# A change to a kernel

A Trainium2 kernel in raw Bass. Each change is traced through the code before it is run; then its result is given, and at the end why.

## The inputs

From the reference program:

~~~python
D_MODEL = 1024
BATCH = 1
SEQ = 1024
DEPTH = 1
CHUNK = 64
PLE_DIM = 256
EPS = 1e-6
A_HEADS = 4
A_DK = 128
A_DV = 128
A_WIDTH = A_HEADS * A_DV
B_HEADS = 8
B_HD = 64
B_WIDTH = B_HEADS * B_HD
B_LEFT_CHUNKS = 8
B_BAND = (B_LEFT_CHUNKS + 1) * CHUNK
MAX_REL = 128
N_REL = 2 * MAX_REL + 1
D_FF = ((8 * D_MODEL // 3 + 255) // 256) * 256
IN_SIZES = (A_HEADS * A_DK, A_HEADS * A_DK, A_WIDTH, A_WIDTH,
            B_WIDTH, B_WIDTH, B_WIDTH,
            D_MODEL, D_MODEL)
D_IN = sum(IN_SIZES)
DEPTH_2 = 2
N_A = max(1, DEPTH_2 // 2)
N_B = DEPTH_2 - N_A
D_RNN = 1280
RNN_BLOCKS = 10
RNN_BW = D_RNN // RNN_BLOCKS
CONV_WIDTH = 4
LRU_C = 8.0
N_HEADS = 8
QK_NOPE = 128
QK_ROPE = 64
V_DIM = 128
KV_RANK = 256
Q_RANK = 384
ROPE_THETA = 10000.0
Q_BLOCK = 128
ATTN_SCALE = (QK_NOPE + QK_ROPE) ** -0.5
_drawn_inputs = setup_inputs
def setup_inputs(seed=0):
    out = dict(first_inputs(seed))
    for name, value in second_inputs(seed + 1).items():
        if name != "x":
            out[name + "_2"] = value
    return out
def setup_inputs(seed=0):
    import zlib
    import numpy as np
    out = dict(_drawn_inputs(seed))
    spreads = {}
    factors = {'norm_mix_g': 6.799,
     'hgrn_onorm_g': 8.0,
     'attn_qnorm_g': 8.0,
     'attn_knorm_g': 8.0,
     'attn_rel_bias': 6.69,
     'norm_ffn_g': 6.873,
     'norm_ple_g': 8.0,
     'norm_a_2': 6.205,
     'b_rg_2': 8.0,
     'b_ig_2': 8.0,
     'norm_kv_2': 8.0,
     'kv_norm_2': 8.0,
     'norm_b_2': 8.0,
     'q_norm_2': 8.0,
     'final_norm_2': 2.838}
    for name, (base, spread) in spreads.items():
        noise = np.random.default_rng([zlib.crc32(name.encode()), seed]).standard_normal(out[name].shape)
        drawn = base * np.exp(spread * noise) if base else spread * noise
        out[name] = __import__('jax').numpy.asarray(drawn.astype(out[name].dtype))
    for name, factor in factors.items():
        out[name] = (out[name] * factor).astype(out[name].dtype)
    return out
~~~

## The kernel

This version passes the check below. Parts that the changes do not touch are left out, as marked.

~~~python
import numpy as np
from contextlib import ExitStack
import concourse.bass as bass
from concourse import mybir
F32 = mybir.dt.float32
F32R = mybir.dt.float32r
ACT = mybir.ActivationFunctionType
ALU = mybir.AluOpType
AX = mybir.AxisListType
P = 128
D = 1024
S = 1024
HALF = 512
EPS = 1e-6
DC = D // P
A_HEADS = 4
HEADS_B = 8
HD_B = 64
D_FF = 2816
FF_GROUPS = (8, 8, 6)
# ... lines 21 to 25 left out
LEVELS = (64, 32, 16, 8, 4, 2, 1)
NT = S // P
G_MIX, G_FFN, G_PLE, G_A, G_KV, G_B, G_FIN = 0, 8, 16, 24, 32, 40, 48
# ... lines 29 to 41 left out
STAGE = {}
_u = _t = 0
for _name, _n, _T, _C in STREAM:
    STAGE[_name] = (_u, _t, _n, _T, _C)
# ... lines 46 to 51 left out
    H, r = n // 8, n % 8
# ... lines 53 to 57 left out
CG = GH * P
# ... lines 59 to 73 left out
def source_of(u):
    for stage in ("za0", "za1"):
        u0, _, n, _, _ = STAGE[stage]
        if u0 <= u < u0 + n:
            return ZA_SOURCE[ZA_ORDER[(u - u0) // 2]] + GH * int(stage[2]) + (u - u0) % 2
    for stage in GATE_FIRST:
        u0, _, n, _, _ = STAGE[stage]
        if u0 <= u < u0 + n:
            return 12 + gate_unit(stage, u - u0)
    if FF_UNIT <= u < FF_UNIT + 2 * FF:
        return u + 8 * ff_group((u - FF_UNIT) // 2)[0]
    for g in range(3):
        u0, _, n, _, _ = STAGE[f"dn{g}"]
        if u0 <= u < u0 + n:
            return FF_UNIT + 2 * sum(FF_GROUPS[:g + 1]) + 8 * g + u - u0
    for stage, first in (("zqk", 0), ("zv", 8)):
        u0, _, n, _, _ = STAGE[stage]
        if u0 <= u < u0 + n:
            return first + u - u0
    return u
BAND_UNITS = 8
FF = D_FF // P
FF_UNIT = STAGE["gu"][0]
# ... lines 97 to 100 left out
FF_ORDER += [(n, p) for n in range(2, FF) for p in PRODUCTS]
PRODUCT_INDEX = {item: k for k, item in enumerate(FF_ORDER)}
def product_index(n, p):
    return PRODUCT_INDEX[n, p]
# ... lines 105 to 111 stand in the diff
    return 4 * ((g + s + 1) % 2) + q
def block_before(b):
    return max((e for e in range(b) if BLOCK_PLACE[e] == BLOCK_PLACE[b]), default=None)
def block_freed(b):
    e = block_before(b)
    return product_index(FF - 1, (5, 3, 6)[BLOCK_PLACE[b]]) if e is None else down_index(e // 7, e % 7, 3)
def block_is_late(b):
    e = block_before(b)
# ... lines 120 to 126 stand in the diff
    g = 0 if m < 8 else 1 if m < 16 else 2
    return g, m - 8 * g
def half_of(h):
    return slice(h * HALF, (h + 1) * HALF)
def items_of(eng, n, body, start=0):
    first = start // 2
# ... lines 133 to 146 left out
def await_at_least(eng, semaphore, count):
    if not isinstance(count, int) or count > 0:
        eng.wait_ge(semaphore, count)
def fused_kernel(nc, a):
    ctx = ExitStack()
    with ctx:
        def sem(name):
            return ctx.enter_context(nc.semaphore(name))
        BASE = (nc.sbuf_base + 31) // 32 * 32
        REG = 32768
        def at(name, shape, off, dt=F32):
            return nc.alloc_sbuf_tensor_at(name, shape, dt, offset=BASE + off)
# ... lines 159 to 164 left out
        MISC = RING + 24576
        rstd = at("rstd", [P, S], MISC)
        sq = at("squares", [P, 2, S], MISC + 4096)
        acc = at("square_sum", [P, S], MISC + 12288)
# ... lines 169 to 174 left out
        def V(c, n=1):
            return vec[:, c:c + n]
# ... lines 177 to 179 left out
        def full(name, region, dt=F32, kib=0, chunks=8):
            return at(name, [P, chunks, S], R(region, kib), dt)
        def f32(t):
            return t.bitcast(F32)
# ... lines 184 to 219 left out
        x2 = full("x_mid", 2)
# ... lines 221 to 229 left out
        gate_sq, first_copy, up_late = sq[:, 0], sq[:, 1, 0:HALF], sq[:, 1, HALF:S]
        up_early = acc[:, 0:HALF]
        act_raw = full("act_raw", 0)
        block_places = [[at(f"act_block{k}_{part}", [P, 4, HALF], R(r, kib + 8 * i), F32R) for i, part in enumerate(("high", "low"))]
                        for k, (r, kib) in enumerate(((1, 0), (1, 16), (3, 0)))]
        act_corner = at("act_corner", [P, 4, HALF], R(3, 16))
        units_early, units_late = at("down_units_early", [P, 2, 1024], R(3, 24)), at("down_units_late", [P, 4, 1024], R(4, 16))
        row_sums, row_changes = at("down_row_sums", [P, 4, HALF], R(4, 0)), at("down_row_changes", [P, 4, HALF], R(4, 8))
# ... lines 238 to 244 stand in the diff
        yH, yL = full("rnn_y_high", 2, F32R, 0, RB), full("rnn_y_low", 3, F32R, 8, RB)
        conv = at("rnn_conv", [P, S], MISC + 4096)
        convH, convL = at("rnn_conv_high", [P, S], MISC + 8192, F32R), at("rnn_conv_low", [P, S], R(4, 16), F32R)
# ... lines 248 to 250 left out
        w_riH, w_riL = [at(f"rnn_gate_weights_{n}", [P, 2 * P], R(4, k), F32R) for n, k in (("high", 30), ("low", 31))]
        x4 = full("x_late", 0)
        h5H, h5L = full("h_kv_high", 1, F32R), full("h_kv_low", 4, F32R)
# ... lines 254 to 285 left out
        s_h = sem("chunk_high")
        s_l = sem("chunk_low")
# ... lines 288 to 294 left out
        s_bsq, s_bsum, s_bln, s_brstd, s_bn = [sem(f"head_norm_{n}") for n in ("square", "sum", "ln", "rstd", "done")]
        s_vT, s_vt = sem("v_transposed"), sem("v_by_token")
        s_bconst, s_bias, s_biased = sem("band_constants"), sem("bias_masked"), sem("band_scores_biased")
        s_hg, s_ha, s_hp, s_hk, s_hscan = sem("hgrn_gate_silu"), sem("hgrn_softplus"), sem("hgrn_logf"), sem("hgrn_k"), sem("hgrn_scan")
        s_lD, s_lE, s_lQ, s_lS, s_lP = [sem(f"level_{n}") for n in ("difference", "decay", "qk", "scores", "placed")]
        s_hm, s_hclear = sem("level_masks_loaded"), sem("hgrn_attn_cleared")
        s_eb, s_qe, s_kb, s_ke, s_kd = [sem(f"state_{n}") for n in ("exp_b", "q", "k_difference", "exp_k", "k")]
        s_iT, s_iTe = sem("values_transposed"), sem("values_by_token")
        s_hT, s_hTe = sem("keys_transposed"), sem("keys_by_token")
        s_hU, s_hst, s_hO, s_hOe = sem("state_update"), sem("state_new"), sem("hgrn_o"), sem("hgrn_o_read")
        s_h2, s_hn, s_hrstd, s_hw = sem("o_squared"), sem("o_summed"), sem("o_rstd"), sem("o_normed")
        s_hout, s_oh, s_ol = sem("o_gated"), sem("branch_high"), sem("branch_low")
        s_gin = [sem(f"gates_in{j}") for j in range(2)]
# ... lines 308 to 315 stand in the diff
        s_ri, s_sg, s_ix, s_a, s_T, s_rs, s_rw = [sem(f"rnn_{n}") for n in ("products", "sigmoid", "ix", "a", "tanh", "sqrt", "chain")]
        s_yg, s_yh, s_yl = sem("rnn_y"), sem("rnn_y_high"), sem("rnn_y_low")
        s_xs5, s_xld5, s_cconst = sem("x_spilled_2"), sem("x_reloaded_2"), sem("mla_constants")
        s_c2, s_cs, s_crstd, s_cw, s_cwh, s_cwl = [sem(f"latent_{n}") for n in ("square", "sum", "rstd", "chain", "high", "low")]
# ... lines 320 to 322 left out
        s_krH, s_krL, s_qrH, s_qrL = [sem(f"{n}_rope_{part}") for n in "kq" for part in ("high", "low")]
        s_qnH = sem("nope_high")
        s_y7h, s_y7l = sem("mla_y_high"), sem("mla_y_low")
        class Continued:
            def __init__(self, semaphore, start):
                self.semaphore, self.start = semaphore, start
            def at(self, count):
                return self.semaphore, self.start + count
        weight_sum, weight_low = Continued(s_lD, 28), Continued(s_kb, 4)
        weight_high, copied = Continued(s_lE, 28), Continued(s_hOe, 16)
        product_done, result_read, result_scaled = Continued(s_hO, 16), Continued(s_lP, 36), Continued(s_lQ, 28)
        result_sum = Continued(s_hw, 8)
# ... lines 335 to 341 stand in the diff
        last_squares, last_sums = Continued(s_first_high, 1), Continued(s_first_low, 1)
        block = ctx.enter_context(nc.Block())
        def base(stage):
            u0, t0, n, T, C = STAGE[stage]
            return u0, t0, n * T, MM_PER_UNIT // (2 * T)
        def mm_count(stage, item, h):
            u0, _, _, inc = base(stage)
# ... lines 349 to 384 left out
        def down_unit(m):
            return w_staged[:, m] if m < 2 else units_early[:, m - 2] if m < 4 else units_late[:, m - 4]
        def down_unit_loaded(g, m):
            if m < 2:
# ... lines 389 to 395 stand in the diff
                return (row_sums if p == 5 else row_changes)[:, q, 0:width]
            first = 0 if p in (1, 7) else width
            return down_unit(q if p in (1, 2, 3) else q + 4)[:, first:first + width]
        def down_slot(g, s, q):
            place = slice(q % 2 * HALF, q % 2 * HALF + DOWN_CHUNKS[g] * P)
            return [w[:, q // 2, place] for w in (w_high, w_low)]
        def act_block(g, second, late):
            kh = DOWN_CHUNKS[g]
            return act_raw[:, second * kh:(second + 1) * kh, half_of(late)]
        def corner_block_of(g):
            return act_corner[:, 0:DOWN_CHUNKS[g]]
        def block_source(b):
            g, p = b // 7, DOWN_STEPS[b % 7]
            return corner_block_of(g) if p == 6 else act_block(g, *{1: (0, 0), 2: (1, 0), 5: (0, 0), 7: (0, 1), 3: (1, 1), 4: (1, 0)}[p])
        def block_split(b):
            return [t[:, 0:DOWN_CHUNKS[b // 7]] for t in block_places[BLOCK_PLACE[b]]]
        def block_changed(g, which):
# ... lines 413 to 420 stand in the diff
                u = 2 * i + j
                await_at_least(sp, s_split, u - 1)
                sp.dma_start(w_staged[:, j], a["weights"][bass.ds(u - shift, 1)].rearrange("u p n -> p (u n)")).then_inc(s_load[j], 16)
            def load_columns(u, unit, chunks, width, first, n, place, signal):
                j = u % 2
                src = a["weights"][unit][:, 0:chunks * width].rearrange("p (c n) -> p c n", c=chunks)[:, :, first:first + n]
                pitch = n if place is None else HALF
                start = 0 if place is None else place
                dst = w_staged[:, j, 0:chunks * pitch].rearrange("p (c n) -> p c n", c=chunks)[:, :, start:start + n]
                sp.dma_start(dst, src).then_inc(signal, 16)
            def load_mla_pair(p):
                g, k = p // 2, p % 2
                u = STAGE[f"uqr{p}"][0]
                sp.wait_ge(s_split, u - 1)
                load_columns(u, K_UNIT + 4 + 3 * g, 3, 2 * P, k * P, P, None, s_load[u % 2])
                u += 1
                sp.wait_ge(s_split, u - 1)
                sp.dma_start(w_staged[:, u % 2], a["weights"][K_UNIT + 5 + 3 * g + k]).then_inc(s_load[u % 2], 16)
                u += 1
                sp.wait_ge(s_split, u - 1)
                load_columns(u, K_UNIT + g, 2, HALF, k * 2 * P, 2 * P, 0, s_load[u % 2])
                load_columns(u, K_UNIT + 2 + g, 2, HALF, k * 2 * P, 2 * P, 2 * P, s_value_load)
            def load_unit(u):
                await_at_least(sp, s_split, u - 1)
                sp.dma_start(w_staged[:, u % 2], a["weights"][source_of(u)]).then_inc(s_load[u % 2], 16)
            def store_gates(stage, t):
                for h in range(2):
                    sp.wait_ge(s_free[bank_of(stage, t, h)], use_of(stage, 0, t) + 1)
                    sp.dma_start(a["gates"][gate_unit(stage, t)][:, half_of(h)], gate_stage(stage)[:, h]).then_inc(s_gst[h], 16)
            load_unit(0)
            for k in range(4):
                sp.dma_start(x1[:, 2 * k], a["xT"][:, 2 * k]).then_inc(s_xe[k], 16)
                sp.dma_start(x1[:, 2 * k + 1], a["xT"][:, 2 * k + 1]).then_inc(s_x[k], 16)
# ... lines 454 to 460 left out
            def load_pair(n):
                if n == 1:
                    sp.wait_ge(s_mm, MM_PER_UNIT * FF_UNIT)
                if n >= 2:
                    sp.wait_ge(*weight_low.at(product_index(n - 2, 4) + 1))
                for i in range(2):
                    u = FF_UNIT + 2 * n + i
                    if n == 0:
                        sp.wait_ge(s_split, u - 1)
                    sp.dma_start(staged(n, i), a["weights"][source_of(u)]).then_inc(pair_loaded[n % 2][i], 16)
            def store_act(m):
                sp.wait_ge(s_act, 2 * m + 2)
                sp.dma_start(act_scratch(m), tmp[:]).then_inc(act_stored.semaphore, 16)
            def load_act(m):
                g, r = ff_group(m)
                sp.wait_ge(*act_stored.at(16 * (m + 1 if g < 2 else FF)))
                if g:
                    sp.wait_ge(*block_low.at(17 + 7 * (g - 1) + (5 if r < 4 else 7)))
                else:
                    sp.wait_ge(*product_done.at(product_index(FF - 1, 1 if r < 4 else 2) + 1))
# ... lines 481 to 496 stand in the diff
                load_pair(n + 2)
                store_act(n)
            u0 = STAGE["dn0"][0]
            for m in range(2):
                load_down_unit(0, m)
# ... lines 502 to 515 stand in the diff
                load_mla_pair(p)
            items_of(sp, K_UNIT + 20, lambda i, j: load(i, j, 2), K_UNIT + 12)
            items_of(sp, LOADS, lambda i, j: load(i, j, 10), K_UNIT + 20)
            for n, h in enumerate((1, 0)):
                for first, last in ((0, 2), (2, 4), (4, 6), (6, 7), (7, 8)):
                    sp.wait_ge(s_fin, DC * n + last)
                    sp.dma_start(a["outT"][:, first:last, half_of(h)], out_sb[:, first:last, half_of(h)]).then_inc(s_out, 16)
            sp.wait_ge(s_out, 10 * 16)
        @block.gpsimd
        def _(pool):
# ... lines 526 to 532 left out
            def split_low(i, j):
                pool.wait_ge(s_wh, 2 * i + j + 1)
                nc.gpsimd.tensor_tensor(w_low[:, j], w_staged[:, j], f32(w_high[:, j]), ALU.subtract).then_inc(s_split, 1)
# ... lines 536 to 543 left out
            def level_difference(g, n):
# ... lines 545 to 549 left out
                size, part = LEVELS[n // 2], half_part(n % 2)
                b_ = hb[:, part].rearrange("p (n w) -> p n w", w=2 * size)
                nc.gpsimd.tensor_tensor(hd[:, part].rearrange("p (n w) -> p n w", w=2 * size), b_,
                                        b_[:, :, size - 1:size].broadcast_to([P, 4 * CG // (2 * size), 2 * size]), ALU.subtract).then_inc(s_lD, 1)
# ... lines 554 to 587 left out
            def weight_lowered(n, p):
                k = product_index(n, p)
                pool.wait_ge(*weight_high.at(k + 1))
                H, L = weight_slot(k)
# ... lines 592 to 600 left out
            def change_of_all(n):
                if n == 1 or n >= 3:
                    pool.wait_ge(*weight_low.at(product_index(n - 1, 6) + 1))
                weight_summed(weight_sums_of(n)[:, 1], weight_source(n, 1), weight_sums_of(n)[:, 0], ALU.subtract, 4 * n + 1)
            def changed_in_place(n):
                A11, A12, A21 = [weight_source(n, p) for p in (1, 2, 7)]
                pool.wait_ge(*weight_low.at(product_index(n, 2) + 1))
# ... lines 608 to 636 left out
                    weight_lowered(n, p)
            def down_lowered(g, s, q):
                k = down_index(g, s, q)
# ... lines 640 to 664 stand in the diff
            pool.wait_ge(s_split, FF_UNIT + 2 * FF + 24)
            u0 = STAGE["proj"][0]
            for u in (u0, u0 + 1):
                pool.wait_ge(s_load[u % 2], 16 * (u // 2 + 1 - FF // 2 - 9))
                pool.wait_ge(*product_done.at(down_index(2, 6, 1 + 2 * (u - u0)) + 1))
                nc.gpsimd.tensor_copy(w_high[:, u % 2], w_staged[:, u % 2]).then_inc(s_wh, 1)
                pool.wait_ge(s_wh, u + 1)
                nc.gpsimd.tensor_tensor(w_low[:, u % 2], w_staged[:, u % 2], f32(w_high[:, u % 2]), ALU.subtract).then_inc(s_split, 1)
# ... lines 673 to 717 left out
        def _(pe):
# ... lines 719 to 766 left out
            def low(q):
                return lambda r: (s_l, 8 * q + r + 1)
# ... lines 769 to 774 stand in the diff
            def projected(stage, t, h, first=0, last=DC):
                bank, tok, slot = projection_bank(stage, t, h), half_of(h), (STAGE[stage][0] + t) % 2
                if first == 0:
                    if h == 0:
                        pe.wait_ge(s_split, STAGE[stage][0] + t + 1)
                    if bank < 4:
                        await_at_least(pe, s_free[bank], use_of(stage, 0, t))
                    elif stage == "za0":
# ... lines 783 to 1000 left out
            def product(n, p):
# ... lines 1002 to 1030 left out
            def down_product(g, s, q):
# ... lines 1032 to 1043 left out
                added = s in (2, 4, 5, 6)
# ... lines 1045 to 1114 left out
            def mla_matmuls(m, i_tile, pitch, chunks, column, high_low, h):
                bank, slot = mla_bank(m), i_tile % 2
                H, L = high_low
# ... lines 1118 to 1248 left out
        def _(act):
# ... lines 1250 to 1299 left out
            def forget_logarithm(g, k, steps=(0, 1, 2)):
                zf, zq, part = z[g]["f"], z[g]["q"], half_part(k)
# ... lines 1302 to 1343 left out
            for g in range(2):
# ... lines 1345 to 1372 left out
                for c in range(NT):
                    part = slice(c * CG, (c + 1) * CG)
# ... lines 1375 to 1469 left out
            def block_heightened(p, c, scale=1.0):
                H = blocks[p][0]
# ... lines 1472 to 1563 left out
            def block_high_of(b):
                g, s = b // 7, b % 7
                act.wait_ge(*product_done.at(block_freed(b) + 1))
                if s < 2:
                    for r in range(s * DOWN_CHUNKS[g], (s + 1) * DOWN_CHUNKS[g]):
                        act.wait_ge(*act_loaded(8 * g + r))
                elif s != 5:
                    act.wait_ge(*block_changed(g, {2: "corner", 3: "change", 4: "late", 6: "less"}[s]))
                nc.scalar.activation(block_split(b)[0], block_source(b), ACT.Copy).then_inc(block_high.semaphore, 1)
# ... lines 1573 to 1593 stand in the diff
            unit_heightened(0, 0, 1)
            block_high_of(1)
# ... lines 1596 to 1621 stand in the diff
                act.wait_ge(s_free[bank_of("pleg", j, 1)], use_of("pleg", i, j) + 1)
                nc.scalar.activation(tmp[:], tmp[:], ACT.Sigmoid).then_inc(s_sig, 1)
                act.wait_ge(s_pz, m + 1)
                await_at_least(act, s_l, m + (8 * 3 - 1))
                nc.scalar.activation(sq[:, j], chunk_of(x2, m), ACT.Square)
                nc.scalar.activation(chunk_of(h4H, m), chunk_of(x2, m), ACT.Copy, scale=vec[:, bass.ds(m + G_A, 1)]).then_inc(s_h, 1)
                act.dma_start(chunk_of(a["x_spill_rnn"], m), chunk_of(x2, m)).then_inc(s_xs3, 16)
# ... lines 1629 to 1633 left out
            def y_high(n):
                act.wait_ge(s_yg, n + 1)
                nc.scalar.activation(chunk_of(yH, n), chunk_of(rgate, n), ACT.Copy).then_inc(s_yh, 1)
            def rnn_decay(n):
# ... lines 1638 to 1643 left out
                nc.scalar.activation(chunk_of(xb, n), r_buf[:], ACT.Exp, scale=derived_of(1)).then_inc(s_a, 1)
                act.wait_ge(s_a, n + 1)
                nc.scalar.activation(r_buf[:], r_buf[:], ACT.Tanh, scale=derived_of(11)).then_inc(s_T, 1)
# ... lines 1647 to 1652 left out
            def rnn_block(n):
# ... lines 1654 to 1656 left out
                nc.scalar.activation(w_riH[:], w_ri[:, n] if static else w_ri[:, bass.ds(n, 1)], ACT.Copy).then_inc(s_wrh, 1)
# ... lines 1658 to 1734 left out
            def mla_normed(n):
                q, nk = n % 4, mla.items[n][2]
                act.wait_ge(mla.inverted, n + 1)
                nc.scalar.activation(mla.probs[:, n % 2, 0:nk * P], mla.probs[:, n % 2, 0:nk * P], ACT.Copy,
                                     scale=stat[:, 12 + q:13 + q]).then_inc(s_normed, 1)
# ... lines 1740 to 1781 left out
        def _(dve):
            def low_of(L, source, H):
                return nc.vector.tensor_tensor(L, source, f32(H), ALU.subtract)
# ... lines 1785 to 1858 left out
            def log_forget(g, k):
                zf, zi, zq, part = z[g]["f"], z[g]["i"], z[g]["q"], half_part(k)
# ... lines 1861 to 1863 left out
            def log_key(g, k):
                zf, zi, zq, part = z[g]["f"], z[g]["i"], z[g]["q"], half_part(k)
# ... lines 1866 to 1923 left out
            def place(g, m):
                size = LEVELS[m // 2]
                late = lambda t: t.rearrange("p g (n two s) -> p g n two s", two=2, s=size)[:, :, :, 1]
# ... lines 1927 to 1955 left out
            def o_gated(g, q):
                part = slice(q * 2 * CG, (q + 1) * 2 * CG)
# ... lines 1958 to 2115 left out
            def scaled_difference(out, x, scale, subtracted):
                return nc.vector.scalar_tensor_tensor(out=out, in0=x, scalar=scale, in1=subtracted, op0=ALU.mult, op1=ALU.subtract)
            def raw(p, c):
                return raw_blocks[p][:, c]
            def block_lowered(p, c, scale=1.0):
                H, L = blocks[p]
# ... lines 2122 to 2134 left out
            for m in range(DC):
                c, early, late = m % 4, half_of(0), half_of(1)
# ... lines 2137 to 2148 left out
                else:
                    scaled_difference(blocks[2][1][:, c], x2[:, m, early], gain(m), f32(blocks[2][0][:, c]))
                    second = scaled_difference(blocks[3][1][:, c], x2[:, m, late], gain(m), f32(blocks[3][0][:, c]))
# ... lines 2152 to 2165 left out
            def result(n, p, out, other):
                dve.wait_ge(*product_done.at(product_index(n, p) + 1))
                nc.vector.tensor_tensor(out, ps[:, product_bank(n, p)], other, ALU.add).then_inc(result_read.semaphore, 1)
                dve.wait_ge(*result_read.at(5 * n + {2: 1, 3: 2, 6: 3, 7: 4, 4: 5}[p]))
            def summed(out, first, second):
                nc.vector.tensor_tensor(out, first, second, ALU.add).then_inc(result_sum.semaphore, 1)
# ... lines 2172 to 2195 left out
            def ff_pair_early(n):
                gate_early = gate_sq[:, half_of(0)]
                result(n, 4, up_early, first_copy)
# ... lines 2199 to 2228 stand in the diff
                dve.wait_ge(*product_done.at(down_index(g, s, q) + 1))
# ... lines 2230 to 2249 stand in the diff
                result(0, 2, gate_early, first_copy)
                for c in range(4):
                    block_lowered(4, c)
# ... lines 2253 to 2267 left out
                dve.wait_ge(*weight_low.at(product_index(1, 6) + 1))
# ... lines 2269 to 2295 left out
                nc.vector.tensor_tensor(tmp[:, half_of(0)], gate_early, up_early, ALU.mult).then_inc(s_act, 1)
            first_pair()
            for n in range(1, FF - 1):
# ... lines 2299 to 2334 stand in the diff
                for h in range(2):
                    read("pleg", i, j, h, lambda p: nc.vector.tensor_tensor(tmp[:, half_of(h)], p, rstd[:, half_of(h)], ALU.mult))
                dve.wait_ge(s_sig, m + 1)
                nc.vector.tensor_tensor(tmp[:], tmp[:], chunk_of(proj, m), ALU.mult).then_inc(s_pc, 1)
                dve.wait_ge(s_pc, m + 1)
                nc.vector.tensor_tensor(chunk_of(x2, m), chunk_of(x2, m), tmp[:], ALU.add).then_inc(s_pz, 1)
            split_x(3, x2, h4H, h4L, G_A, ple_add)
# ... lines 2342 to 2347 left out
            def recurrence(n, between=None):
                dve.wait_ge(s_rs, n + 1)
                nc.vector.scalar_tensor_tensor(out=r_buf[:], in0=chunk_of(xb, n), scalar=1.0, in1=r_buf[:],
                                               op0=ALU.add, op1=ALU.mult).then_inc(s_rw, 1)
# ... lines 2352 to 2356 left out
                nc.vector.tensor_tensor_scan(out=r_buf[:], data0=xb[:].rearrange("p c t -> p (c t)")[:, bass.ds(n * S, S)], data1=i_buf[:], initial=0.0,
                                             op0=ALU.mult, op1=ALU.add).then_inc(s_rw, 1)
# ... lines 2359 to 2361 left out
            def y_low(n):
                dve.wait_ge(s_yh, n + 1)
                low_of(chunk_of(yL, n), chunk_of(rgate, n), chunk_of(yH, n)).then_inc(s_yl, 1)
# ... lines 2365 to 2464 left out
            def mla_read(m):
# ... lines 2466 to 2479 left out
                elif i in (2, 4, 12, 13, 6, 7, 14, 15):
                    h = {2: 0, 4: 1, 12: 0, 13: 1, 6: 0, 7: 1, 14: 0, 15: 1}[i]
                    H, L = (q_nopeH, q_nopeL) if i in (2, 4, 12, 13) else (k_nopeH, k_nopeL)
# ... lines 2483 to 2674 left out
~~~

## The check

Each version is built for the chip and then run in the instruction-level simulator with its race detector on. The run must end, and the outputs must be finite and agree with the reference within bounds. A version can fail by a data race, a semaphore race, a deadlock, NaN or inf, wrong values, a read of memory that it has not written, or a refusal by the build. The simulator fills memory that was never written with NaN and refuses most reads of bytes that still belong to an earlier tile. The race detector takes semaphore waits and drains, with what follows from them, as order. Queue order serves between TensorE's matmuls and transposes, except in the row-tile case below; on another engine it does not order a compute instruction's write after an earlier compute instruction's read, whatever the distance. It also counts as data races, when nothing orders them, two engines on one PSUM bank and 32-partition quadrant, reads included; two matmuls from different row tiles of one tiling mode into one bank and quadrant; and two Pool instructions in which different Q7 cores both read or both write the same 16 partitions, the cores being counted from each operand's start partition. A wait on an engine's compute instruction covers its earlier compute instructions. Most reads of SBUF or PSUM bytes last written under another tensor's name are refused, padding included.

## Change 1, to the kernel above

~~~diff
--- before.py
+++ after.py
@@ -105,7 +105,7 @@
 DOWN_STEPS = (1, 2, 6, 5, 7, 3, 4)
 DOWN_CHUNKS = (4, 4, 3)
 BLOCKS = 7 * len(DOWN_CHUNKS)
-BLOCK_PLACE = (0, 1, 2, 0, 1, 2, 0, 2, 0, 1, 2, 0, 1, 2, 1, 2, 0, 1, 2, 0, 1)
+BLOCK_PLACE = (0, 1, 2) * 6 + (0, 1, 0)
 def down_index(g, s, q):
     return 7 * FF + 28 * g + 4 * s + q
 def down_bank(g, s, q):
@@ -120,7 +120,7 @@
     return e is not None and e == b - 2
 def down_target(s, q):
     return {0: (q, 0), 1: (q, 0), 2: (q, 1), 3: (q + 4, 1), 4: (q + 4, 1), 5: (q, 1), 6: (q + 4, 0)}[s]
-HALVES_READY = (1, 4, 5, 6)
+EARLY_LOWS = 2
 def product_bank(n, p):
     return PRODUCT_BANKS[product_index(n, p) % 6]
 def ff_group(m):
@@ -238,7 +238,7 @@
         h2H, h2L = full("h_ple_high", 3, F32R), full("h_ple_low", 4, F32R)
         proj = full("ple_proj", 0)
         p_in = full("p_in", 0, F32, 0, 2)
-        pH, pL = full("p_high", 0, F32R, 24, 2), full("p_low", 1, F32R, 0, 2)
+        pH, pL = full("p_high", 0, F32R, 24, 2), full("p_low", 1, F32R, 16, 2)
         h4H, h4L = full("h_rnn_high", 0, F32R), full("h_rnn_low", 1, F32R)
         xb = full("rnn_in", 2, F32, 0, RB)
         rgate = full("rnn_gate", 3, F32, 8, RB)
@@ -308,8 +308,8 @@
         s_mg, s_mgh, s_mgl = sem("merged"), sem("merged_high"), sem("merged_low")
         s_x2 = sem("x_mid_loaded_then_p")
         s_silu, s_act = sem("silu"), sem("act")
-        s_psq, s_psum = sem("ple_half_squared"), sem("ple_half_summed")
-        s_ph, s_pl, s_sig, s_pc, s_pz = [sem(f"ple_{n}") for n in ("high", "low", "sigmoid", "product", "added")]
+        s_row_added = [sem(f"down_rows_added{q}") for q in range(4)]
+        s_pl, s_sig, s_pc, s_pz = [sem(f"ple_{n}") for n in ("low", "sigmoid", "product", "added")]
         s_xs3 = sem("x_spilled")
         s_rg, s_cv, s_ch, s_cl = sem("rnn_gate_silu"), sem("conv_chain"), sem("conv_high"), sem("conv_low")
         s_wri, s_wrh, s_wrl = sem("gate_weights_loaded"), sem("gate_weights_high"), sem("gate_weights_low")
@@ -335,7 +335,8 @@
         act_stored, pair_loaded = Continued(s_hm, 16), [s_load, s_gin]
         block_raw, block_high, block_low, corner_term = Continued(s_hst, 14), Continued(s_h2, 16), Continued(s_hout, 8), Continued(s_iTe, 8)
         output_read = Continued(s_l, 52)
-        row_sum, units_loaded = Continued(s_hw, 8 + 3 * FF), [Continued(t, 8) for t in (s_vT, s_vt, s_hT, s_hTe)]
+        ple_squared, ple_summed, p_high_done = Continued(s_eb, 6), Continued(s_hclear, 2), Continued(s_bconst, 32)
+        row_sent, late_loaded, negated = [Continued(t, 8) for t in (s_vT, s_vt, s_hT, s_hTe)], Continued(s_bias, 2 * HEADS_B), Continued(s_iT, 8)
         squares_lowered, latent_added = Continued(s_ha, 12), Continued(s_hscan, 2)
         s_out, s_fin = sem("out_stored"), sem("out_ready")
         s_first_high, s_first_low = sem("first_half_high"), sem("first_half_low")
@@ -389,7 +390,20 @@
                 return s_load[m], 8 * FF_UNIT + 16 * (FF // 2 + g + 1)
             if m < 4:
                 return s_gin[m - 2], 64 + 16 * (FF // 2 + g + 1)
-            return units_loaded[m - 4].at(16 * (g + 1))
+            return late_loaded.at(64 * (g + 1))
+        def row_stage(g, q, name):
+            if name == "base":
+                return row_sent[q].at(16 * (g + 1))
+            return s_row_added[q], 64 * g + 16 * (1 + ("sum", "change", "late", "first").index(name))
+        def negated_at(g, kind, q):
+            return negated.at(12 * g + 4 * ("change", "late", "first").index(kind) + q + 1)
+        def down_columns(g, m, second):
+            width = DOWN_CHUNKS[g] * P
+            return slice(second * width, (second + 1) * width)
+        def down_source(g, m, second):
+            return a["weights"][source_of(STAGE["dn0"][0] + 8 * g + m)][:, down_columns(g, m, second)]
+        def down_sign(s):
+            return -1.0 if s in (2, 5) else 1.0
         def down_weights(g, s, q):
             width, p = DOWN_CHUNKS[g] * P, DOWN_STEPS[s]
             if p in (5, 6):
@@ -413,8 +427,6 @@
             return block_raw.at(20 + 4 * g + {"change": 1, "corner": 2, "late": 3, "less": 4}[which])
         def down_read(g, s, q):
             return result_read.at(5 * FF + 28 * g + 4 * s + q + 1)
-        def half_place(i):
-            return sq[:, i // 2 % 2, half_of(i % 2)]
         @block.sync
         def _(sp):
             def load(i, j, shift=0):
@@ -481,16 +493,29 @@
                 sp.dma_start(act_raw[:, r], act_scratch(m)).then_inc(act_loaded(m)[0], 16)
             def load_down_unit(g, m):
                 if g:
-                    sp.wait_ge(*weight_low.at(down_index(g - 1, 5 if m < 4 else 6, m % 4) + 1))
+                    sp.wait_ge(*weight_low.at(down_index(g - 1, 5, m) + 1))
                 elif m < 2:
                     sp.wait_ge(*weight_low.at(product_index(FF - 2, 4) + 1))
-                elif m < 4:
+                else:
                     sp.wait_ge(*product_done.at(product_index(FF - 1, 7) + 1))
-                else:
+                u = STAGE["dn0"][0] + 8 * g + m
+                sp.dma_start(down_unit(m), a["weights"][source_of(u)]).then_inc(down_unit_loaded(g, m)[0], 16)
+            def load_late_weights(g):
+                if not g:
                     sp.wait_ge(*weight_low.at(product_index(FF - 1, 4) + 1))
                     sp.wait_ge(*product_done.at(product_index(FF - 1, 5) + 1))
-                u = STAGE["dn0"][0] + 8 * g + m
-                sp.dma_start(down_unit(m), a["weights"][source_of(u)]).then_inc(down_unit_loaded(g, m)[0], 16)
+                for q in range(4):
+                    if g:
+                        sp.wait_ge(*weight_low.at(down_index(g - 1, 6, q) + 1))
+                    sp.dma_start(down_weights(g, 6, q), down_source(g, 4 + q, 1)).then_inc(late_loaded.semaphore, 16)
+            def load_row_base(g):
+                for q in range(4):
+                    if g:
+                        sp.wait_ge(*weight_low.at(down_index(g - 1, 3, q) + 1))
+                        sp.wait_ge(*row_stage(g - 1, q, "first"))
+                    else:
+                        sp.wait_ge(*product_done.at(7 * FF))
+                    sp.dma_start(down_weights(g, 3, q), down_source(g, 4 + q, 0)).then_inc(row_sent[q].semaphore, 16)
             load_pair(0)
             load_pair(1)
             for n in range(FF - 2):
@@ -502,14 +527,20 @@
             for m in range(8):
                 load_act(m)
             store_act(FF - 2)
-            for m in range(2, 8):
+            for m in range(2, 4):
                 load_down_unit(0, m)
             store_act(FF - 1)
+            load_row_base(0)
+            load_late_weights(0)
             for g in range(1, 3):
-                for r in range(FF_GROUPS[g]):
+                load_row_base(g)
+                for r in range(DOWN_CHUNKS[g - 1]):
                     load_act(8 * g + r)
-                for m in range(8):
+                for m in range(4):
                     load_down_unit(g, m)
+                for r in range(DOWN_CHUNKS[g - 1], FF_GROUPS[g]):
+                    load_act(8 * g + r)
+                load_late_weights(g)
             sp.wait_ge(*weight_low.at(down_index(2, 5, 1) + 1))
             items_of(sp, K_UNIT, load, u0 + 24)
             for p in range(4):
@@ -640,25 +671,37 @@
                 pool.wait_ge(*weight_high.at(k + 1))
                 H, L = down_slot(g, s, q)
                 nc.gpsimd.tensor_tensor(L, down_weights(g, s, q), f32(H), ALU.subtract).then_inc(weight_low.semaphore, 1)
+            def row_added(out, source, q):
+                nc.gpsimd.dma_start(out, source, accum_op=ALU.add).then_inc(s_row_added[q], 16)
+            def rows_summed(g, q):
+                pool.wait_ge(*row_stage(g, q, "base"))
+                row_added(down_weights(g, 3, q), down_source(g, 4 + q, 1), q)
             def row_changed(g, q):
-                pool.wait_ge(*row_sum.at(4 * g + q + 1))
-                nc.gpsimd.tensor_tensor(down_weights(g, 2, q), down_weights(g, 0, q), down_weights(g, 3, q), ALU.subtract).then_inc(weight_sum.semaphore, 1)
+                pool.wait_ge(*negated_at(g, "change", q))
+                pool.wait_ge(*row_stage(g, q, "sum"))
+                row_added(down_weights(g, 2, q), down_weights(g, 3, q), q)
             def second_row_changed(g, q):
-                nc.gpsimd.tensor_tensor(down_weights(g, 4, q), down_weights(g, 4, q), down_weights(g, 0, q), ALU.subtract).then_inc(weight_sum.semaphore, 1)
+                pool.wait_ge(*negated_at(g, "late", q))
+                pool.wait_ge(*row_stage(g, q, "change"))
+                row_added(down_weights(g, 4, q), down_source(g, 4 + q, 0), q)
             def first_row_changed(g, q):
-                pool.wait_ge(*weight_low.at(down_index(g, 1, q) + 1))
-                pool.wait_ge(*weight_sum.at(4 * FF + 12 * g + q + 1))
-                nc.gpsimd.tensor_tensor(down_weights(g, 5, q), down_weights(g, 5, q), down_weights(g, 2, q), ALU.add).then_inc(weight_sum.semaphore, 1)
+                pool.wait_ge(*negated_at(g, "first", q))
+                pool.wait_ge(*row_stage(g, q, "late"))
+                row_added(down_weights(g, 5, q), down_weights(g, 2, q), q)
+            for q in range(4):
+                down_lowered(0, 0, q)
             for g in range(3):
-                for s in range(7):
+                for q in range(4):
+                    rows_summed(g, q)
+                if g == 0:
                     for q in range(4):
-                        down_lowered(g, s, q)
-                        if s == 1:
-                            row_changed(g, q)
-                        if s == 2:
-                            second_row_changed(g, q)
-                        if s == 3:
-                            first_row_changed(g, q)
+                        down_lowered(0, 1, q)
+                for q in range(4):
+                    row_changed(g, q)
+                for q in range(4):
+                    second_row_changed(g, q)
+                for q in range(4):
+                    first_row_changed(g, q)
             nc.gpsimd.tensor_tensor(derived[0:1, 72:73], V(V_ONE)[0:1], V(V_ONE)[0:1], ALU.add).then_inc(s_wh, 2 * FF + 24)
             pool.wait_ge(s_wh, FF_UNIT + 2 * FF + 24)
             nc.gpsimd.tensor_tensor(derived[0:1, 72:73], V(V_ONE)[0:1], V(V_ONE)[0:1], ALU.add).then_inc(s_split, 2 * FF + 24)
@@ -769,6 +812,8 @@
             def norm(n, q):
                 def hook():
                     pe.wait_ge(*((s_sum0, 8) if n == 0 else (s_l, 8 * q + 8)))
+                    if n == 2:
+                        pe.wait_ge(*ple_summed.at(DC))
                     for h in range(2):
                         nc.tensor.matmul(ps[:, 4 + h], ones[:], acc[:, half_of(h)], start=True, stop=True).then_inc(s_nsum, 1)
                 return hook
@@ -1573,21 +1618,35 @@
             def unit_heightened(g, s, q):
                 k = down_index(g, s, q)
                 act.wait_ge(*product_done.at(k - 3))
-                if s in (0, 6):
-                    act.wait_ge(*down_unit_loaded(g, q if s == 0 else q + 4))
-                elif s == 3:
-                    act.wait_ge(*row_sum.at(4 * g + q + 1))
+                if s == 0:
+                    act.wait_ge(*down_unit_loaded(g, q))
+                elif s == 6:
+                    act.wait_ge(*down_unit_loaded(g, q + 4))
                 elif s != 1:
-                    act.wait_ge(*weight_sum.at(4 * FF + 12 * g + {2: 0, 4: 4, 5: 8}[s] + q + 1))
-                nc.scalar.activation(down_slot(g, s, q)[0], down_weights(g, s, q), ACT.Copy).then_inc(weight_high.semaphore, 1)
-            def half_squared(s, q):
-                i = 4 * HALVES_READY.index(s) + q
-                m, late = down_target(s, q)
+                    act.wait_ge(*row_stage(g, q, {2: "change", 3: "sum", 4: "late", 5: "first"}[s]))
+                nc.scalar.activation(down_slot(g, s, q)[0], down_weights(g, s, q), ACT.Copy, scale=down_sign(s)).then_inc(weight_high.semaphore, 1)
+            def change_negated(g, q):
+                act.wait_ge(*down_unit_loaded(g, q))
+                if g:
+                    act.wait_ge(*weight_low.at(down_index(g - 1, 2, q) + 1))
+                    act.wait_ge(*row_stage(g - 1, q, "first"))
+                else:
+                    act.wait_ge(*product_done.at(7 * FF))
+                nc.scalar.activation(down_weights(g, 2, q), down_weights(g, 0, q), ACT.Copy, scale=-1.0).then_inc(negated.semaphore, 1)
+            def late_negated(g, q):
+                if g:
+                    act.wait_ge(*weight_low.at(down_index(g - 1, 4, q) + 1))
+                else:
+                    act.wait_ge(*weight_low.at(product_index(FF - 1, 4) + 1))
+                    act.wait_ge(*product_done.at(product_index(FF - 1, 5) + 1))
+                nc.scalar.activation(down_weights(g, 4, q), down_weights(g, 0, q), ACT.Copy, scale=-1.0).then_inc(negated.semaphore, 1)
+            def first_negated(g, q):
+                act.wait_ge(*weight_low.at(down_index(g, 1, q) + 1))
+                nc.scalar.activation(down_weights(g, 1, q), down_weights(g, 1, q), ACT.Copy, scale=-1.0).then_inc(negated.semaphore, 1)
+            def last_high(s, q):
+                m = down_target(s, q)[0]
                 act.wait_ge(*down_read(2, s, q))
-                await_at_least(act, s_psum, i - 3)
-                nc.scalar.activation(half_place(i), x2[:, m, half_of(late)], ACT.Square).then_inc(s_psq, 1)
-                if s >= 5:
-                    nc.scalar.activation(h2H[:, m], x2[:, m], ACT.Copy, scale=V(G_PLE + m)).then_inc(s_h, 1)
+                nc.scalar.activation(h2H[:, m], x2[:, m], ACT.Copy, scale=V(G_PLE + m)).then_inc(s_h, 1)
             block_high_of(0)
             gate_silu(n, 0)
             unit_heightened(0, 0, 0)
@@ -1596,26 +1655,41 @@
             gate_silu(n, 1)
             unit_heightened(0, 0, 2)
             unit_heightened(0, 0, 3)
+            for q in range(4):
+                change_negated(0, q)
+            for q in range(4):
+                late_negated(0, q)
             for t in range(BLOCKS):
-                s, squares = t % 7, t >= BLOCKS - 7 and t % 7 in HALVES_READY
-                if t + 2 < BLOCKS and not block_is_late(t + 2):
-                    block_high_of(t + 2)
-                if t == BLOCKS - 2:
+                g, s = t // 7, t % 7
+                if t == BLOCKS - 3:
                     act.wait_ge(*block_low.at(17 + BLOCKS - 2))
                     act.dma_start(p_in[:], a["pT"]).then_inc(s_x2, 16)
                 if t == BLOCKS - 1:
                     act.wait_ge(s_x2, 32)
                     for c in range(2):
-                        nc.scalar.activation(pH[:, c], p_in[:, c], ACT.Copy).then_inc(s_ph, 1)
+                        nc.scalar.activation(pH[:, c], p_in[:, c], ACT.Copy).then_inc(p_high_done.semaphore, 1)
+                if t + 2 < BLOCKS and not block_is_late(t + 2):
+                    block_high_of(t + 2)
                 for q in range(4):
                     if t + 1 < BLOCKS:
                         unit_heightened((t + 1) // 7, (t + 1) % 7, q)
-                    if squares and q:
-                        half_squared(s, q - 1)
-                if squares:
-                    half_squared(s, 3)
+                    if s == 1:
+                        first_negated(g, q)
+                    if s == 6 and g < 2:
+                        change_negated(g + 1, q)
+                    if g == 2 and s >= 5 and q:
+                        last_high(s, q - 1)
+                if s == 6 and g < 2:
+                    for q in range(4):
+                        late_negated(g + 1, q)
+                if g == 2 and s >= 5:
+                    last_high(s, 3)
                 if t + 2 < BLOCKS and block_is_late(t + 2):
                     block_high_of(t + 2)
+            for m in range(DC):
+                if m >= 2:
+                    act.wait_ge(*ple_summed.at(m - 1))
+                nc.scalar.activation(sq[:, m % 2], x2[:, m], ACT.Square).then_inc(ple_squared.semaphore, 1)
             norm_rstd(2)
             def ple(i, j):
                 m = 2 * i + j
@@ -2199,30 +2273,45 @@
                 rescaled(up_early, 0).then_inc(result_sum.semaphore, 1)
                 dve.wait_ge(*result_sum.at(3 * n + 3))
                 nc.vector.tensor_tensor(tmp[:, half_of(0)], gate_early, up_early, ALU.mult).then_inc(s_act, 1)
-            def block_low_of(b):
-                dve.wait_ge(*block_high.at(16 + b + 1))
-                H, L = block_split(b)
-                low_of(L, block_source(b), H).then_inc(block_low.semaphore, 1)
-            def blocks_changed(b):
-                g, s = b // 7, b % 7
-                if s == 0:
-                    nc.vector.tensor_tensor(act_block(g, 0, 0), act_block(g, 0, 1), act_block(g, 0, 0), ALU.subtract).then_inc(block_raw.semaphore, 1)
-                elif s == 1:
+            def block_low_of(b, second=None):
+                (H, L), source = block_split(b), block_source(b)
+                if second is None:
+                    dve.wait_ge(*block_high.at(16 + b + 1))
+                    low_of(L, source, H).then_inc(block_low.semaphore, 1)
+                    return
+                part = slice(2, None) if second else slice(0, 2)
+                if not second:
+                    dve.wait_ge(*block_high.at(16 + b + 1))
+                low = low_of(L[:, part], source[:, part], H[:, part])
+                if second:
+                    low.then_inc(block_low.semaphore, 1)
+            def block_changed_to(g, which):
+                if which == "change":
+                    out, first, second, operation = act_block(g, 0, 0), act_block(g, 0, 1), act_block(g, 0, 0), ALU.subtract
+                elif which == "corner":
                     dve.wait_ge(*block_changed(g, "change"))
                     if g == 0:
                         dve.wait_ge(*product_done.at(product_index(FF - 1, 7) + 1))
-                    nc.vector.tensor_tensor(corner_block_of(g), act_block(g, 0, 0), act_block(g, 1, 1), ALU.subtract).then_inc(block_raw.semaphore, 1)
-                    nc.vector.tensor_tensor(act_block(g, 0, 1), act_block(g, 0, 1), act_block(g, 1, 1), ALU.subtract).then_inc(block_raw.semaphore, 1)
-                elif s == 2:
+                    out, first, second, operation = corner_block_of(g), act_block(g, 0, 0), act_block(g, 1, 1), ALU.subtract
+                elif which == "late":
+                    out, first, second, operation = act_block(g, 0, 1), act_block(g, 0, 1), act_block(g, 1, 1), ALU.subtract
+                else:
                     dve.wait_ge(*block_changed(g, "corner"))
-                    nc.vector.tensor_tensor(act_block(g, 1, 0), act_block(g, 1, 0), corner_block_of(g), ALU.add).then_inc(block_raw.semaphore, 1)
-            def rows_summed(g, q):
-                if g:
-                    dve.wait_ge(*weight_low.at(down_index(g - 1, 3, q) + 1))
+                    out, first, second, operation = act_block(g, 1, 0), act_block(g, 1, 0), corner_block_of(g), ALU.add
+                nc.vector.tensor_tensor(out, first, second, operation).then_inc(block_raw.semaphore, 1)
+            def down_lowered(g, s, q):
+                H, L = down_slot(g, s, q)
+                dve.wait_ge(*weight_high.at(down_index(g, s, q) + 1))
+                if down_sign(s) < 0:
+                    low = scaled_difference(L, down_weights(g, s, q), -1.0, f32(H))
                 else:
-                    dve.wait_ge(*product_done.at(7 * FF))
-                dve.wait_ge(*down_unit_loaded(g, q + 4))
-                nc.vector.tensor_tensor(down_weights(g, 3, q), down_weights(g, 4, q), down_weights(g, 6, q), ALU.add).then_inc(row_sum.semaphore, 1)
+                    low = low_of(L, down_weights(g, s, q), H)
+                low.then_inc(weight_low.semaphore, 1)
+            def last_low(s, q):
+                m = down_target(s, q)[0]
+                dve.wait_ge(s_h, 16 + m + 1)
+                nc.vector.scalar_tensor_tensor(out=h2L[:, m], in0=x2[:, m], scalar=V(G_PLE + m), in1=f32(h2H[:, m]),
+                                               op0=ALU.mult, op1=ALU.subtract).then_inc(s_l, 1)
             def down_added(g, s, q):
                 m, late = down_target(s, q)
                 x = x2[:, m, half_of(late)]
@@ -2230,20 +2319,6 @@
                 if s in (1, 4):
                     dve.wait_ge(*down_read(g, s - 1, q))
                 nc.vector.tensor_tensor(x, ps[:, down_bank(g, s, q)], x, ALU.add).then_inc(result_read.semaphore, 1)
-            def half_summed(s, q):
-                i = 4 * HALVES_READY.index(s) + q
-                m, late = down_target(s, q)
-                total = acc[:, half_of(late)]
-                dve.wait_ge(s_psq, i + 1)
-                if i in (0, 4):
-                    nc.vector.tensor_copy(total, half_place(i)).then_inc(s_psum, 1)
-                else:
-                    dve.wait_ge(s_psum, i)
-                    nc.vector.tensor_tensor(total, total, half_place(i), ALU.add).then_inc(s_psum, 1)
-                if s >= 5:
-                    dve.wait_ge(s_h, 16 + m + 1)
-                    nc.vector.scalar_tensor_tensor(out=h2L[:, m], in0=x2[:, m], scalar=V(G_PLE + m), in1=f32(h2H[:, m]),
-                                                   op0=ALU.mult, op1=ALU.subtract).then_inc(s_l, 1)
             def first_pair():
                 gate_early, gate_late = gate_sq[:, half_of(0)], gate_sq[:, half_of(1)]
                 dve.wait_ge(*copied.at(1))
@@ -2299,36 +2374,49 @@
                 ff_pair(n)
                 ff_pair_early(n)
             last_pair(FF - 1)
-            blocks_changed(0)
             block_low_of(1)
-            blocks_changed(1)
+            block_changed_to(0, "change")
+            block_changed_to(0, "corner")
+            dve.wait_ge(*weight_low.at(down_index(0, EARLY_LOWS, 0)))
             for t in range(BLOCKS):
                 g, s = t // 7, t % 7
-                if s == 0:
-                    for q in range(4):
-                        rows_summed(g, q)
-                if t + 2 < BLOCKS and not block_is_late(t + 2):
-                    block_low_of(t + 2)
-                    blocks_changed(t + 2)
                 if t == BLOCKS - 1:
                     dve.wait_ge(*product_done.at(down_index(2, 5, 3) + 1))
                     for c in range(2):
-                        dve.wait_ge(s_ph, c + 1)
+                        dve.wait_ge(*p_high_done.at(c + 1))
                         low_of(pL[:, c], p_in[:, c], pH[:, c]).then_inc(s_pl, 1)
                 for q in range(4):
                     down_added(g, s, q)
-                    if g == 2 and s in HALVES_READY and q:
-                        half_summed(s, q - 1)
-                if g == 2 and s in HALVES_READY:
-                    half_summed(s, 3)
+                    if EARLY_LOWS <= t + 1 < BLOCKS:
+                        down_lowered((t + 1) // 7, (t + 1) % 7, q)
+                    if g == 2 and s >= 5 and q:
+                        last_low(s, q - 1)
+                    if t and s == 0 and q == 0:
+                        block_changed_to(g, "corner")
+                    if q in (1, 2) and t + 2 < BLOCKS and not block_is_late(t + 2):
+                        block_low_of(t + 2, q - 1)
+                    if q == 3:
+                        if s == 1:
+                            block_changed_to(g, "late")
+                        elif s == 2:
+                            block_changed_to(g, "less")
+                        elif s == 6 and g < 2:
+                            block_changed_to(g + 1, "change")
+                if g == 2 and s >= 5:
+                    last_low(s, 3)
                 if t + 2 < BLOCKS and block_is_late(t + 2):
                     block_low_of(t + 2)
-                    blocks_changed(t + 2)
             for t in range(DC):
                 if t == 6:
                     dve.wait_ge(s_mm, mm_count("proj", 7, 1))
                 for h in range(2):
                     read("proj", t // 2, t % 2, h, lambda p: nc.vector.tensor_copy(proj[:, t, half_of(h)], p))
+                dve.wait_ge(*ple_squared.at(t + 1))
+                if t == 0:
+                    nc.vector.tensor_copy(acc[:], sq[:, 0]).then_inc(ple_summed.semaphore, 1)
+                else:
+                    dve.wait_ge(*ple_summed.at(t))
+                    nc.vector.tensor_tensor(acc[:], acc[:], sq[:, t % 2], ALU.add).then_inc(ple_summed.semaphore, 1)
             norm_rstd(2)
             def ple_add(i, j):
                 m = 2 * i + j
~~~

### Trace

**Step 1. Hunks in order.**
- `BLOCK_PLACE` becomes `(0, 1, 2) * 6 + (0, 1, 0)`, 21 entries. `EARLY_LOWS = 2` replaces `HALVES_READY`.
- `pL` moves to region 1, KiB 16.
- Semaphores: `s_row_added[4]` is new and `s_psq`, `s_psum`, `s_ph` go. `ple_squared`, `ple_summed`, `p_high_done`, `row_sent`, `late_loaded`, `negated` continue older semaphores.
- Helpers: `row_stage`, `negated_at`, `down_source`, `down_sign`. `half_place` goes.
- SP: late weights and row bases are loaded by column halves, and the act loads are split in two.
- Pool: row sums and changes become accumulating DMAs. Only weight lows s=0,1 of g=0 stay there.
- PE: `norm` waits `ple_summed` for n == 2.
- ACT: negations, scaled highs, `block_high_of` before the q loop, squares after the loop.
- DVE: weight lows, block lows in two parts, and the block changes spread over q.

**Step 2. Block places.** Blocks 0 to 17 cycle 0,1,2; 18, 19, 20 take 0, 1, 0. For b=3 to 19, `block_before(b)` is b-3, so `block_is_late` is false. For b=20 it is 18 = b-2, so only block 20 is late. Thus block_high_of(t+2) comes at the head of ACT's iteration t for every t up to 17.

**Step 3. `pL` and `p_in`.** `pL` is 2 x 1024 fp32, 8 KiB, on the high part of place 1. Place 1's last block is 19, that is g=2, s=5. DVE writes `pL` after `product_done.at(down_index(2, 5, 3) + 1)`, so its readers are finished. `p_in` covers chunks 0 and 1 of `act_raw`, which blocks 19 and 20 (chunks 3 to 5) do not read. ACT first waits `block_low.at(17 + BLOCKS - 2)`. The initial increments behind that constant are left out; under either plausible base, block 18's low is covered.

**Step 4. Signs of the weight sums.** ACT writes -w0 at s=2's place and Pool accumulates the row sum, which gives w3 - w0, the negative of the former w0 - w3; `down_sign(2)` is -1. At s=4, -w0 plus the first half of unit q+4 is the former difference, sign +1. At s=5, -w1 plus (w3 - w0) is the negative of the former value, sign -1. The low uses `scaled_difference(L, ..., -1.0, f32(H))`, that is -w - H. The signs agree.

**Step 5. Accumulating DMAs.** Can two accumulates meet? For one q, "sum" waits the base load; "change" waits "sum" and the negation; "late" waits "change"; "first" waits "late". Each sits on `s_row_added[q]` with full multiples of 16 between, so no two are in flight on one semaphore. They are issued from `nc.gpsimd`, and the Trainium skill's DMA page gives accumulation to that queue only. The next group's base waits `row_stage(g - 1, q, "first")`, which protects the bytes still being read.

**Step 6. Weight lows.** Pool lowers s=0 and s=1 of g=0. DVE waits `weight_low.at(down_index(0, EARLY_LOWS, 0))`, eight down lows, before taking over, so the two engines' increments are ordered. DVE's write of a `w_low` slot follows `weight_high`, which ACT gave after `product_done.at(k - 3)`, the slot's previous product.

**Step 7. First trip, t=0.** ACT's head issues block_high_of(2): s=2, so it waits `block_changed(0, "corner")`, value 22 of `block_raw`. DVE issues block_changed_to(0, "change") and (0, "corner") before the loop, and before its wait for the eight lows. ACT therefore passes and gives `weight_high` for (0,1,q), Pool lowers it, and DVE enters the loop. There is no cycle here.

**Step 8. Trips in the middle, g=0.** At t=1 ACT wants block 3, "change" of g=0: done. At t=2 it wants block 4, "late": DVE issued it at t=1, q=3. Could that be late for ACT? ACT's iteration 1 supplies all four `weight_high` of t+1=2 before iteration 2 begins, so DVE reaches q=3 of trip 1. At t=3 block 5 waits no change. At t=4 block 6 wants "less", issued at t=2, q=3. At t=6, q=3, DVE issues `block_changed_to(1, "change")`, value 25.

**Step 9. The trip t=7 (g=1, s=0).** ACT's order is:
- `block_high_of(t + 2)`, with t+2 = 9: g=1, s=2, so `act.wait_ge(*block_changed(g, {2: "corner", ...}[s]))`, value 20 + 4 + 2 = 26;
- only then `unit_heightened((t + 1) // 7, (t + 1) % 7, q)`, that is (1, 1, 0) first, which increments `weight_high`.

DVE's order in its own trip 7, q=0, is:
- `down_added(1, 0, 0)`;
- `down_lowered(1, 1, 0)`, because 2 <= 8 < 21; it begins with `dve.wait_ge(*weight_high.at(down_index(g, s, q) + 1))`;
- only then `if t and s == 0 and q == 0: block_changed_to(g, "corner")`.

Does another instruction supply either value? The corner of g=1 is issued in one place, this trip. `unit_heightened(1, 1, 0)` is issued in one place, ACT's iteration 7; the calls before the loop name only (0, 0, q). By the end of ACT's iteration 6 `weight_high` covers s=0 of g=1, and DVE asks for one more.

So ACT waits for `block_raw` 26, which DVE gives after its wait on `weight_high`; DVE waits for the `weight_high` that ACT gives after its wait on `block_raw`. Both queues run in order (the Trainium skill's TensorE page calls ACT and DVE strict FIFO), so neither wait can be overtaken.

**Step 10. Could a surplus count release it?** `block_raw` gets change, corner, late, less in that order in each group, four per group, the same arithmetic as `20 + 4 * g`. At the stop it holds 25 on that base. A larger initial count is in lines left out, but the unchanged formula must identify each change exactly for the earlier version to have been ordered. The same holds for `weight_high`, whose reader takes H straight after it.

**Step 11. Remaining places.** Does SP or Pool stop earlier? Row bases for g=1 need weight lows of (0,3,q), given on DVE's trip 2, and "first", which needs ACT's trip 1. Act chunks 8 to 11 need block 4's low, and 12 to 15 need block 6's, given on trip 4. Units of g=1 need lows (0,5,m), trip 4. Late weights need (0,6,q), trip 5. All come before trip 7. The final squares alternate two `sq` slots under `ple_summed.at(m - 1)`, and `norm` waits the eighth sum; both lie beyond the stop.

**Step 12. Weighing.** The places, signs, accumulates and hand-over of the lows hold. The cycle of step 9 occurs on every schedule, since it lies in the program order of two queues, and g=0 escapes only because its corner is issued before the loop. No earlier certain fault was found in the printed lines. The run is expected to stop with ACT and DVE waiting on each other in the second group of the down projection.

Verdict before the run: it deadlocks (chance of passing: 4 in 100).

### Result

The version deadlocked.

~~~text
DeadlockException: Deadlock detected!
simulate(): machine quiescent with 20 timeline(s) still parked — deadlock:
  core 0 I-15734: parked on SemWait { wait: SyncWait { sync_type: semaphore, id: 164, ant_name: Some("state_new"), wait_mode: sem_ge_imm, wait_value: Some(40), wait_reg: None }, receive_overhead_ns: 8 }
  core 0 I-1826: parked on SemWait { wait: SyncWait { sync_type: semaphore, id: 159, ant_name: Some("values_transposed"), wait_mode: sem_ge_imm, wait_value: Some(29), wait_reg: None }, receive_overhead_ns: 8 }
  core 0 I-19287: parked on SemWait { wait: SyncWait { sync_type: semaphore, id: 148, ant_name: Some("level_decay"), wait_mode: sem_ge_imm, wait_value: Some(215), wait_reg: None }, receive_overhead_ns: 7 }
[cut]
~~~

## Trying a fix

Step 9 found this cycle. `state_new` 40 is `block_raw` 14 + 26, ACT's wait for group 1's corner; `level_decay` 215 is `weight_high` 28 + 187, DVE's wait for (1, 1, 0). `values_transposed` 29 is `negated_at(1, "first", 0)`, Pool waiting behind ACT. The corner must precede that DVE wait, in group 2 too.

~~~diff
--- before.py
+++ after.py
@@ -2388,10 +2388,10 @@
                 for q in range(4):
                     down_added(g, s, q)
+                    if t and s == 0 and q == 0:
+                        block_changed_to(g, "corner")
                     if EARLY_LOWS <= t + 1 < BLOCKS:
                         down_lowered((t + 1) // 7, (t + 1) % 7, q)
                     if g == 2 and s >= 5 and q:
                         last_low(s, q - 1)
-                    if t and s == 0 and q == 0:
-                        block_changed_to(g, "corner")
                     if q in (1, 2) and t + 2 < BLOCKS and not block_is_late(t + 2):
                         block_low_of(t + 2, q - 1)
~~~

The corner now needs only the product of `down_added(g, 0, 0)` and the change issued on the trip before, so ACT can pass its wait in trips 7 and 14. Its operands were loaded before the high of block 8 or 15, on which DVE has already waited. No count or byte range changes. The main risk is a second fault behind the first: the left-out PE order around `norm(2)`, or a race in the later groups. Chance of passing: 77 in 100.

The patched version passed the check.

The pass confirms the cycle and shows that no second fault stood behind it in the simulator; the patched version was not run on a chip. This cures the fault and adds no wait. It gives up only the corner's later place after the weight low. "The corner must precede" is too strong: to break this cycle, ACT could instead issue `unit_heightened` for q == 0 before `block_high_of(t + 2)`.

## Why change 1 failed

The rule, from the code: in an in-order queue, a wait needs an increment that is not queued behind a wait which, directly or through further queues, depends on this queue's later work. Before the change Pool did the down lows, so DVE had no `weight_high` wait there, and `blocks_changed(8)` issued group 1's corner in trip 6. A chip would hang too (not run): the Trainium skill's page on debugging hangs lists unsatisfiable semaphore waits as a cause.

The trace in hindsight. Step 9 decided the case, and its cause stands.

Step 3's base for `block_low` and step 10's remark on an initial count rested on left-out lines; the printed waits settle step 10's doubt. The failing run did not exercise the signs, accumulating DMAs and places of steps 2 to 6 to the end. The patched version leaves those lines unchanged, so its pass supports them in the simulator.

To carry over. When a change moves work between two in-order engines inside a software-pipelined loop, write each engine's waits and increments in program order for the trips of a later group as well, since work issued before the loop can hide a cycle in the first group.
